# A change to a kernel

A Trainium2 kernel in raw Bass. Each change is traced through the code before it is run; then its result is given, and at the end why.

## The inputs

From the reference program:

~~~python
D_MODEL = 2048
BATCH = 1
SEQ = 256
DEPTH = 1
MEM_LEN = 256
GRID_W = 64
N_MIXERS = 4
GROUP_W = D_MODEL // N_MIXERS
ML_HEADS = 4
ML_DH = GROUP_W // ML_HEADS
ML_CHUNK = 64
ML_CONV = 3
HG_HEADS = 4
HG_DK = GROUP_W // HG_HEADS
HG_CHUNK = 16
FN_GROUPS = 4
FN_CH = GROUP_W // FN_GROUPS
NA_HEADS = 8
NA_DH = GROUP_W // NA_HEADS
NA_KH = 8
NA_KW = 16
XA_HEADS = 4
XA_DH = D_MODEL // XA_HEADS
MOE_GROUPS = 4
MOE_PER_GROUP = 8
MOE_EXPERTS = MOE_GROUPS * MOE_PER_GROUP
MOE_TOPK = 2
MOE_FF = D_MODEL // 4
MOE_BLOCK = 128
EPS = 1e-6
F32 = jnp.float32
IN_SIZES = (GROUP_W, GROUP_W, GROUP_W, GROUP_W, 4 * ML_HEADS,
            GROUP_W, GROUP_W, GROUP_W, GROUP_W, GROUP_W,
            GROUP_W,
            GROUP_W, GROUP_W, GROUP_W)
IN_W = 13 * GROUP_W + 4 * ML_HEADS
kernel_name = 'hybrid_parallel_heads_hmoe_encoder'
_drawn_inputs = setup_inputs
def setup_inputs(seed: int = 0) -> dict:
    key = jax.random.key(seed)
    ks = jax.random.split(key, 24)
    nrm = lambda k, shape, scale: jax.random.normal(k, shape, F32) * scale
    gain = lambda k, shape: 1.0 + 0.02 * jax.random.normal(k, shape, F32)
    gate_base = jnp.tile(jnp.concatenate([jnp.zeros((ML_HEADS,), F32), jnp.linspace(3.0, 6.0, ML_HEADS, dtype=F32)]), 2)
    dsc = D_MODEL ** -0.5
    return {
        'x': nrm(ks[0], (BATCH, SEQ, D_MODEL), 1.0),
        'mem': nrm(ks[1], (BATCH, MEM_LEN, D_MODEL), 1.0),
        'norm_mix': gain(ks[2], (DEPTH, D_MODEL)),
        'norm_cross': gain(ks[3], (DEPTH, D_MODEL)),
        'norm_ffn': gain(ks[4], (DEPTH, D_MODEL)),
        'norm_final': gain(ks[5], (D_MODEL,)),
        'norm_mem': gain(ks[6], (D_MODEL,)),
        'w_in': nrm(ks[7], (DEPTH, D_MODEL, IN_W), dsc),
        'mlstm_conv': nrm(ks[8], (DEPTH, ML_CONV, 2 * GROUP_W), ML_CONV ** -0.5),
        'mlstm_gate_bias': gate_base[None, :] + nrm(ks[9], (DEPTH, 4 * ML_HEADS), 0.1),
        'hgrn_lower_bound': nrm(ks[10], (DEPTH, GROUP_W), 0.1),
        'na_rpb': nrm(ks[11], (DEPTH, NA_HEADS, 2 * NA_KH - 1, 2 * NA_KW - 1), 0.05),
        'group_gain': gain(ks[12], (DEPTH, D_MODEL)),
        'w_out': nrm(ks[13], (DEPTH, D_MODEL, D_MODEL), dsc),
        'xa_wq': nrm(ks[14], (DEPTH, D_MODEL, D_MODEL), dsc),
        'xa_wk': nrm(ks[15], (DEPTH, D_MODEL, D_MODEL), dsc),
        'xa_wv': nrm(ks[16], (DEPTH, D_MODEL, D_MODEL), dsc),
        'xa_wo': nrm(ks[17], (DEPTH, D_MODEL, D_MODEL), dsc),
        'moe_router_group': nrm(ks[18], (DEPTH, D_MODEL, MOE_GROUPS), dsc),
        'moe_router_expert': nrm(ks[19], (DEPTH, D_MODEL, MOE_EXPERTS), dsc),
        'moe_w1': nrm(ks[20], (DEPTH, MOE_EXPERTS, D_MODEL, MOE_FF), dsc),
        'moe_w3': nrm(ks[21], (DEPTH, MOE_EXPERTS, D_MODEL, MOE_FF), dsc),
        'moe_w2': nrm(ks[22], (DEPTH, MOE_EXPERTS, MOE_FF, D_MODEL), MOE_FF ** -0.5),
    }
def setup_inputs(seed=0):
    import zlib
    import numpy as np
    out = dict(_drawn_inputs(seed))
    spreads = {}
    factors = {'norm_cross': 8.0, 'norm_final': 7.543, 'norm_mem': 8.0, 'na_rpb': 2.695, 'norm_ffn': 8.0}
    for name, (base, spread) in spreads.items():
        noise = np.random.default_rng([zlib.crc32(name.encode()), seed]).standard_normal(out[name].shape)
        drawn = base * np.exp(spread * noise) if base else spread * noise
        out[name] = jnp.asarray(drawn.astype(out[name].dtype))
    for name, factor in factors.items():
        out[name] = (out[name] * factor).astype(out[name].dtype)
    return out
~~~

## The kernel

This version passes the check below. Parts that the changes do not touch are left out, as marked.

~~~python
from contextlib import ExitStack
import numpy as np
import concourse.bass as bass
from concourse import mybir
ALU = mybir.AluOpType
ACT = mybir.ActivationFunctionType
AX = mybir.AxisListType
F32 = mybir.dt.float32
I32 = mybir.dt.int32
U32 = mybir.dt.uint32
U8 = mybir.dt.uint8
F32R = mybir.dt.float32r
P = 128
D = 2048
KT = D // P
T = 256
NT = T // P
GW = 512
NH = 4
CH = 4
# ... lines 21 to 23 left out
NE = 32
NG = 4
PG = NE // NG
ECH = 4
UNIT = 2
IN_PARTS = (10, 11)
LAST = ((0, 512), (512, 512), (1024, 512), (1536, 256), (1792, 256))
# ... lines 31 to 33 left out
EPS = 1e-6
GRID_W = 64
NA_H = 8
NA_D = 64
# ... lines 38 to 44 left out
W_IN = [
# ... lines 46 to 57 left out
TURN_BANK = (4, 7, 5, 6)
# ... lines 59 to 81 left out
    before = (c[:, None] < c[None, :]) * 1.0
# ... lines 83 to 118 left out
def load_order():
    order = []
# ... lines 121 to 149 left out
def program(nc, ins, out, dbg=None):
    dbg = dbg or {}
    with ExitStack() as ctx:
# ... lines 153 to 157 left out
        arena = Arena(sb("arena", [P, 202 * 256]))
        extra = Arena(sb("extra", [P, 16 * 256]))
        def at_r(name, kib, shape):
            return nc.alloc_sbuf_tensor_at(name, shape, F32R, offset=base + int(kib * 1024))
# ... lines 162 to 166 left out
        st = sb("stats", [P, 64])
        hmask = sb("hmask", [P, 2 * (HG_LEVELS - 1) * P], U8).rearrange("p (d l t) -> p d l t", d=2, t=P)
        ps = ctx.enter_context(nc.psum_tensor("ps", [P, 8, 512], F32))
# ... lines 170 to 173 left out
        split = {G_IN: (at_r("x_hi", 64, [P, KT, T]), at_r("x_lo", 48, [P, KT, T])),
# ... lines 175 to 177 left out
                 G_XO: (at_r("o_hi", 136, [P, KT, T]), at_r("o_lo", 64, [P, KT, T]))}
        xT = arena(48, KT, T)
        mem = arena(144.25, NT, D)
        y = arena(80, NT, D)
        kT = arena(64, KT, T)
        x0 = arena(112, NT, D)
        x_t, mem_t = arena(80, KT, T), arena(80, KT, T)
        squared = arena(160.25, D)
        v = arena(112, NT, D)
# ... lines 187 to 190 left out
        for n in ("mo", "hq", "hff", "hfb", "hi", "hg", "fu", "nq", "nk", "nv"):
            a_form = n in ("mo", "hi", "hg", "nv")
# ... lines 193 to 223 left out
        htmp = [arena(180.25, NH, T), arena(184.25, NH, T)]
        hone = arena(188.25, T)
        nbias = [arena(189.25, 2, T), arena(191.25, 2, T)]
        ns, npr, npt = arena(148.25, 2, T), arena(150.25, 2, T), arena(152.25, 2, NT, P)
        qT = arena(80, KT, T)
# ... lines 229 to 237 stand in the diff
        sg, hT = arena(201.5, ECH, EB), arena(201, ECH, EB)
        up_ev = arena(52, 2, FF)
        wr = arena(101.5, KT, 36)
        rt = arena(97.5, 1024)
        routec = arena(96, 2 * P + 3 * EB + 2)
        before, ones = routec[:, 0:P], routec[:, P:2 * P]
# ... lines 244 to 259 left out
        assert r_at[0] >= 512
        rank1, weight = small(NE, NT), small(NE, NT)
        count, blocks, blk_in, blk_at, rtmp = [small(NE) for _ in range(5)]
        egrp, gsum, ggate, vdif, w0, w1, negm, over_rank = [small(NT) for _ in range(8)]
# ... lines 264 to 277 stand in the diff
            return unit_of[(n, m, first)] % len(slot_kib) if isinstance(n, int) and n < NE else last_units[(m, first)]
        def piece(n, m, i, many=1):
            kib = slot_kib[slot_of(n, m, i)] + 8 * (i % UNIT)
            home, kib = (arena, kib) if kib < 202 else (extra, kib - 202)
            return home(kib, many * ECH, FF) if m < 2 else home(kib, many, D) if many > 1 else home(kib, D)
        def last_weights(b):
            w = LAST[b][1]
# ... lines 285 to 291 stand in the diff
            if len(shape) == 2:
                return vv.rearrange("p (a b) -> p a b", b=shape[1])
            if len(shape) == 3:
                return vv.rearrange("p (a b c) -> p a b c", b=shape[1], c=shape[2])
            return vv
        S = {}
        for n in ["xt_in0", "xt_in1", "x0_in", "x_in", "mem_in", "mem_t_in", "front_in", "cmix_in", "cdft_in", "cmask_in", "wg_in",
                  "bias_in0", "bias_in1", "wr_in", "fgain_in", "out_done",
# ... lines 300 to 303 left out
                  "ml_w", "ml_sw", "ml_pv", "ml_den", "ml_y", "fn_pe", "fn_act", "fn_dve", "yv_mo", "yv_sq", "yv_dve", "yv_ln", "yv_exp",
                  "hp_act", "hp_dve", "h_sub", "h_exp", "h_mulq", "h_mulk", "h_pe", "h_cp", "h_o", "h_oev",
                  "na_s", "na_m", "na_max", "na_p", "na_r", "na_t", "na_tev", "na_o", "na_y", "y_done",
                  "xs_pe", "xs_max", "xs_p", "xs_diag", "xs_t", "xs_tev", "xs_o", "xs_oa", "xs_od",
# ... lines 308 to 314 stand in the diff
        block = ctx.enter_context(nc.Block())
        w_src = {G_WK: "xa_wk", G_WV: "xa_wv", G_WO: "w_out", G_WQ: "xa_wq", G_XO: "xa_wo"}
        g1, g3, g2 = ins["moe_w1"][0], ins["moe_w3"][0], ins["moe_w2"][0]
        def split_chunk(g, i):
            return g * NCH + i, w_hi[0 if g < G_WO else 1]
        def dense_chunk(g, i):
            if g < G_IN:
                w, c0 = ins["w_in"][0], W_IN[g][2]
            else:
                base = G_IN + 4 * ((g - G_IN) // 4)
                w, c0 = ins[w_src[base]][0], 512 * (g - base)
            return w[i * CH * P:(i + 1) * CH * P, c0:c0 + 512].rearrange("(c p) n -> p c n", p=P)
        def of_expert(w, e):
            return w[e] if isinstance(e, int) else w[bass.ds(e, 1)].rearrange("a k n -> (a k) n")
        def expert_rows(e, m, i, many):
            if m < 2:
                return of_expert((g1, g3)[m], e).rearrange("(p k) n -> p k n", k=KT)[:, ECH * i:ECH * (i + many), :]
            rows_ = of_expert(g2, e).rearrange("(p c) d -> p c d", c=ECH)
            return rows_[:, i:i + many, :] if many > 1 else rows_[:, i, :]
        @block.sync
        def _(sp):
# ... lines 336 to 364 left out
            used = ("up_used0", "up_used1", "dn_used")
            def load_unit(at):
                n, m, i = order[at]
                parts, many = (2, 1) if at in IN_PARTS else (1, UNIT)
                for k in range(parts):
                    if at >= len(slot_kib):
                        was_n, was_m, was_i = order[at - len(slot_kib)]
                        sp.wait_ge(S[used[was_m]], was_n * ECH + was_i + (k + 1 if parts == 2 else UNIT))
                    sp.dma_start(piece(n, m, i + k, many), expert_rows(n, m, i + k, many)).then_inc(s_slot[at % len(slot_kib)], 16)
            def load_over(e, n):
                sp.wait_ge(S["dn_used"], n * ECH - ECH)
                sp.wait_ge(S["last_dn"], len(LAST))
                for m in range(3):
                    for i in range(0, ECH, UNIT):
                        sp.dma_start(piece(n, m, i, UNIT), expert_rows(e, m, i, UNIT)).then_inc(s_slot[slot_of(n, m, i)], 16)
# ... lines 380 to 383 left out
                load_dense(g)
            with nc.allow_non_contiguous_dma(reason="router columns"):
                sp.dma_start(wr[:, :, 0:NG], ins["moe_router_group"][0].rearrange("(c p) n -> p c n", p=P)).then_inc(S["wr_in"], 16)
                sp.dma_start(wr[:, :, NG:], ins["moe_router_expert"][0].rearrange("(c p) n -> p c n", p=P)).then_inc(S["wr_in"], 16)
# ... lines 388 to 404 stand in the diff
                if at >= len(order) - 2:
                    was_n, was_m, was_i = order[at - len(slot_kib)]
                    sp.wait_ge(S[used[was_m]], was_n * ECH + was_i + UNIT)
# ... lines 408 to 414 stand in the diff
                    sp.wait_ge(S["fin_dve"], k * NT + (j + 1))
                    sp.wait_ge(S["fin_act"], k * NT + (j + 1))
                    sp.dma_start(out[0, j * P:(j + 1) * P, :], hg[:, j, :]).then_inc(S["out_done"], 16)
            sp.wait_ge(S["tab_dve"], 1)
# ... lines 419 to 427 left out
        def _(pool):
# ... lines 429 to 440 left out
            def gained(j):
                nc.gpsimd.tensor_tensor(hg[:, j, 0:1024], h[:, j, 0:1024], fgain[:, 0:1024], ALU.mult).then_inc(S["f_gain"], 1)
            pool.wait_ge(S["fgain_in"], 16)
            for j in range(NT):
                pool.wait_ge(S["last_add"], NT + j + 1)
# ... lines 446 to 448 left out
            with pool.Fori(0, OVB) as b:
                with pool.If(b < nov):
                    for q in (0, 2):
                        pool.wait_ge(S["c_add"], b * 4 + (4 * (NE - 1) + q + 1))
                        gained(DONE[q][1])
        @block.tensor
        def _(pe):
            mm = nc.tensor.matmul
            def turn(n, src, part=range(KT // 2)):
                for kk in part:
                    if kk >= 2:
                        pe.wait_ge(S["tp_act" if kk % 2 == 0 else "tp_dve"], kk // 2)
                    o_ = bank(4 + kk % 2, 2, NT, P)
# ... lines 462 to 466 left out
            def turn_split(n, src, part=range(KT // 2)):
                for kk in part:
# ... lines 469 to 472 left out
                    o_ = bank(TURN_BANK[kk % 4], 2, NT, P)
# ... lines 474 to 485 left out
            def dense_split(g, feature_major, act, part=range(NCH)):
                b0 = 2 * (g % 2)
                a_hi, a_lo = act
                for i in part:
# ... lines 490 to 493 left out
                    for c in range(CH):
# ... lines 495 to 498 left out
                        if feature_major:
                            for n in range(4):
                                o_ = ps[:, b0 + n // 2, (n % 2) * T:(n % 2 + 1) * T]
# ... lines 502 to 505 left out
                        else:
                            for j in range(NT):
                                o_, rows_ = ps[:, b0 + j, :], slice(j * P, (j + 1) * P)
# ... lines 509 to 550 left out
            def ml_values(hd):
                for w in range(2):
# ... lines 553 to 556 left out
                    o_ = bank(7 if w == 0 else 5, NT, P + 1)
# ... lines 558 to 619 left out
            for s in range(2 * HG_LEVELS):
# ... lines 621 to 629 left out
                for hd in range(NH):
                    if lev < HG_LEVELS - 2:
                        for u in range(NT):
                            for half in range(2):
                                own = slice(half * 64, half * 64 + 64)
                                t_ = qk[:, hd, u * P + half * 64:u * P + half * 64 + 64]
                                last = mm(bank(b0 + u, NH, P)[own, hd, own], t_, t_, start=True, stop=True)
                    elif lev < HG_LEVELS - 1:
                        for u in range(NT):
                            t_ = qk[:, hd, u * P:(u + 1) * P]
# ... lines 640 to 753 left out
            def last_stream(j, i):
                g, (a_hi, a_lo) = G_XO + 3, split[G_XO]
                n_split, hi_ring = split_chunk(g, i)
                o_, rows_ = ps[:, 2 * (g % 2) + j, :], slice(j * P, (j + 1) * P)
# ... lines 758 to 791 left out
            for n in range(4):
# ... lines 793 to 802 left out
                elif n < 3:
# ... lines 804 to 813 left out
            o_ = bank(7, 3, NE)
            for at, left, j, first, done in ((0, before, 0, True, True), (1, before, 1, True, False), (1, ones, 0, False, True),
                                             (2, ones, 0, True, False), (2, ones, 1, False, True)):
                for own in HALVES:
                    last = mm(o_[own, at, :], left[:, own], hit[:, j, :], start=first, stop=done)
            last.then_inc(S["r_pe"], 1)
            def gather(n):
# ... lines 821 to 823 left out
                elif isinstance(n, int) and n == 1:
                    pe.wait_ge(S["xe_dve"], 1)
                else:
                    pe.wait_ge(S["pick_all"], n - 1 if isinstance(n, int) else n)
# ... lines 828 to 831 left out
            def rank_rows(n):
                if not isinstance(n, int):
                    pe.wait_ge(S["xe_dve"], n + 1)
                elif n + 1 < NE:
                    pe.wait_ge(S["xe_dve"], n + 2)
                else:
                    pe.wait_ge(S["pick_all"], n)
                for j in range(NT):
                    of = rank1[:, n, j:j + 1] if isinstance(n, int) else over_rank[:, j:j + 1]
                    last = mm(ps[:, 5, j * P:(j + 1) * P], of.to_broadcast([P, P]), ident, start=True, stop=True)
# ... lines 842 to 856 stand in the diff
                last.then_inc(S["up_used0" if m == 0 else "up_used1"], 1)
            def sums(n):
                if not (isinstance(n, int) and n == 0):
                    pe.wait_ge(S["e_h"], n)
                for m in range(2):
                    pe.wait_ge(S["ev_g" if m == 0 else "ev_u"], n + 1)
                    for c in range(ECH):
                        for own in HALVES:
                            last = mm(bank(2 + m, ECH, EB)[own, c, :], up_ev[:, m, c * P + own.start:c * P + own.stop], stack,
                                      start=True, stop=True)
                    last.then_inc(S["sum_g" if m == 0 else "sum_u"], 1)
            def down(n, i):
                if i == 0:
                    pe.wait_ge(S["e_h"], n + 1)
# ... lines 871 to 877 stand in the diff
                last.then_inc(S["dn_used"], 1)
            def comb(n, q, b0=6, behind=0, at=None):
                u, j = (q // 2, q % 2) if at is None else at
                if q == 0:
                    pe.wait_ge(S["pick_all"], n + 1)
                    pe.wait_ge(S["ev_lo"], n + 1 if isinstance(n, int) else n)
                if not isinstance(n, int):
                    pe.wait_ge(S["c_add"], n * 4 + (q - behind - 4))
                elif 4 * n + q > behind:
                    pe.wait_ge(S["c_add"], n * 4 + (q - behind))
                for part in (d_hi, d_lo):
                    for b in range(2):
                        rows_ = slice(EB * (2 * u + b), EB * (2 * u + b + 1))
                        last = mm(ps[:, b0 + b, :], pick[rows_, j * P:(j + 1) * P], part[rows_, :],
                                  start=(part is d_hi), stop=(part is d_lo))
                last.then_inc(S["c_pe"], 1)
            def products(n):
                sums(n)
                rank_rows(n)
                for i in range(ECH):
                    down(n, i)
            def block_n(n, back, par, then=True, counts=False):
# ... lines 900 to 906 left out
                for i in range(ECH):
# ... lines 908 to 910 left out
                for i in range(ECH):
# ... lines 912 to 915 left out
                products(n)
                for q in range(4):
                    comb(n, q, 6 - 6 * (q % 2), 1, DONE[q])
            gather(0)
            block_n(0, None, 0)
# ... lines 921 to 935 stand in the diff
                last.then_inc(S["last_dn"], 1)
# ... lines 937 to 951 stand in the diff
            for b in range(1, len(LAST)):
                last_products(b)
                for j in range(NT):
                    last_comb(b - 1, j)
            for j in range(NT):
                last_comb(len(LAST) - 1, j)
            pe.wait_ge(S["tab_dve"], 1)
            nov = pe.value_load(table[0:1, 96:97], min_val=0, max_val=OVB)
            with pe.Fori(0, OVB) as b:
                with pe.If(b < nov):
                    pe.wait_ge(S["c_add"], b * 4 + (4 * NE - 4))
                    pe.wait_ge(S["last_add"], NT * len(LAST))
# ... lines 964 to 967 left out
        def _(act):
            fn = nc.scalar.activation
            steps, calls = [0], [0]
            def step(ins_):
                steps[0] += 1
                ins_.then_inc(S["act_step"], 1)
                act.wait_ge(S["act_step"], steps[0])
            def sqrt_table():
                fn(st[:, 60:61], ident[:, 0:1], ACT.Sqrt)
            def exp_table():
                fn(st[:, 60:61], ident[:, 0:1], ACT.Exp)
            def squares(src, to):
                sqrt_table()
                step(fn(to, src[:, 0, :], ACT.Square, accum_out=st[:, 0:1]))
                fn(to, src[:, 1, :], ACT.Square, accum_out=st[:, 1:2]).then_inc(S["sq_act"], 1)
            def rsqrt(w):
                calls[0] += 1
                act.wait_ge(S["var_dve"], calls[0])
                fn(st[:, 16:16 + w], st[:, 8:8 + w], ACT.Sqrt).then_inc(S["rs_act"], 1)
            def turned(n, dst, gain, part=range(KT // 2)):
                for kk in part[::2]:
                    act.wait_ge(S["tp_pe"], n * (KT // 2) + kk + 1)
                    for u in range(2):
                        k = 2 * kk + u
                        last = fn(dst[:, k, :], ps[:, 4 + kk % 2, u * T:(u + 1) * T], ACT.Copy, scale=cols[:, gain * KT + k:gain * KT + k + 1])
                    last.then_inc(S["tp_act"], 1)
            def turned_hi(n, dst, gain, part=range(KT // 2)):
                for kk in part:
                    act.wait_ge(S["ts_pe"], n * (KT // 2) + kk + 1)
                    for u in range(2):
                        k = 2 * kk + u
                        last = fn(dst[:, k, :], ps[:, TURN_BANK[kk % 4], u * T:(u + 1) * T], ACT.Copy, scale=cols[:, gain * KT + k:gain * KT + k + 1])
# ... lines 1000 to 1005 left out
            def high(g, part):
                for i in part:
# ... lines 1008 to 1011 left out
                    for u in range(2):
                        fn(hi_ring[(2 * n + u) % 4][:], ring_a[i][:, 2 * u:2 * u + 2, :], ACT.Copy).then_inc(S["w_hi"], 1)
            def dense_out(g, dst, scale=1.0):
# ... lines 1015 to 1017 left out
                fn(dst, ps[:, 2 * (g % 2), :] if len(dst.shape) == 2 else bank(2 * (g % 2), NH, P), ACT.Copy, scale=scale).then_inc(S["proj_a"], 1)
# ... lines 1019 to 1069 left out
            def memory_hi(part):
                for n in part:
                    act.wait_ge(S["m_gain"], n + 1)
                    fn(split["mem"][0][:, CH * n:CH * (n + 1), :], mem_t[:, CH * n:CH * (n + 1), :], ACT.Copy).then_inc(S["m_hi"], 1)
            gates_f = [flat(buf[name]) for name in ("hff", "hfb")]
            for g in range(G_IN + 1):
# ... lines 1076 to 1100 left out
                if g == G_IN - 1:
                    memory_hi((2, 3))
                    act.wait_ge(S["fn_pe"], 1)
                    fn(fa[:, 0].rearrange("p g c n -> p (g c n)"), flat(ps[:, 4:6, :]), ACT.Copy).then_inc(S["fn_act"], 1)
                    high(g, (2,))
                    act.wait_ge(S["yv_mo"], 1)
                    for j in range(NT):
                        fn(ysq[:, j, :], yml[:, j, :], ACT.Square, accum_out=st[:, j:j + 1]).then_inc(S["yv_sq"], 1)
# ... lines 1109 to 1119 left out
                    fn(yfn[:, 0, :], ps[:, 6, :], ACT.Copy).then_inc(S["fn_act"], 1)
# ... lines 1121 to 1123 left out
                    for j in range(NT):
                        fn(ysq[:, j, :], yfn[:, j, :], ACT.Square, accum_out=st[:, 2 + j:3 + j]).then_inc(S["yv_sq"], 1)
# ... lines 1126 to 1147 left out
            fn(y[:, 0, GW:2 * GW], ps[:, 4, :], ACT.Copy).then_inc(S["h_oev"], 1)
            for m in range(NA_H // 2 * NT):
# ... lines 1150 to 1155 left out
                for u in range(2):
                    fn(npr[:, u, :], ns[:, u, :], ACT.Exp, bias=st[:, 52 + u:53 + u], accum_out=st[:, 54 + u:55 + u]).then_inc(S["na_p"], 1)
# ... lines 1158 to 1162 left out
                fn(npt.rearrange("p u s t -> p (u s t)"), ps[:, 5, :], ACT.Copy).then_inc(S["na_tev"], 1)
# ... lines 1164 to 1194 left out
            def xa_exp(hd):
# ... lines 1196 to 1198 left out
                for j in range(NT):
                    fn(xp[hd][:, j, :], bank(4 + hd, NT, T)[:, j, :], ACT.Exp, bias=st[:, 52 + j:53 + j], scale=st[:, 62 + j:63 + j],
                       accum_out=st[:, 54 + j:55 + j]).then_inc(S["xs_p"], 1)
            def xa_turned(hd):
                act.wait_ge(S["xs_t"], hd + 1)
                fn(flat(xpt[hd]), ps[:, 4 + hd, :], ACT.Copy).then_inc(S["xs_tev"], 1)
            def xa_out_hi(hd):
                b0 = 2 - 2 * (hd % 2)
                act.wait_ge(S["xs_o"], hd + 1)
                fn(split[G_XO][0][:, 4 * hd:4 * hd + 4, :].rearrange("p c t -> p (c t)"), flat(ps[:, b0:b0 + 2, :]), ACT.Copy).then_inc(S["xs_oa"], 1)
# ... lines 1209 to 1228 left out
            def part_square(n, j):
                fn(arena(200, 512), h[:, j, GW * n:GW * (n + 1)], ACT.Square, accum_out=st[:, 44 + 4 * j + n:45 + 4 * j + n]).then_inc(S["sq_part"], 1)
# ... lines 1231 to 1250 left out
            def root_of(j):
                calls[0] += 1
                act.wait_ge(S["var_dve"], calls[0])
                fn(st[:, 16 + j:17 + j], st[:, 8 + j:9 + j], ACT.Sqrt).then_inc(S["rs_act"], 1)
            def normalised(j):
                act.wait_ge(S["rms_dve"], 2 + j)
                fn(hn[:, j, :], h[:, j, :], ACT.Copy, scale=st[:, 40 + j:41 + j]).then_inc(S["hn_act"], 1)
# ... lines 1258 to 1272 left out
            for j in range(NT):
                step(fn(gexp, logit[:, j, 0:NG], ACT.Exp, bias=negm[:, j:j + 1], scale=st[:, 40 + j:41 + j], accum_out=gsum[:, j:j + 1]))
            act.wait_ge(S["r_dve"], 3)
            fn(vdif, vdif, ACT.Exp).then_inc(S["r_act"], 1)
            def up_out(n, m):
                act.wait_ge(S["up_used0" if m == 0 else "up_used1"], n * ECH + ECH)
                if not (isinstance(n, int) and n == 0):
                    act.wait_ge(S["sum_g" if m == 0 else "sum_u"], n)
                fn(up_ev[:, m, :].rearrange("p (c q) -> p c q", c=ECH), ps[:, m, :].rearrange("p (q c) -> p c q", c=ECH), ACT.Copy).then_inc(S["ev_g" if m == 0 else "ev_u"], 1)
            def silu(n):
# ... lines 1283 to 1285 left out
                fn(flat(sg), flat(bank(2, ECH, EB)), ACT.Silu).then_inc(S["e_sg"], 1)
            def down_out():
                fn(d_hi[:], ps[:, 4, :], ACT.Copy).then_inc(S["ev_d"], 1)
            def block_n(n, back):
                if back is not None:
                    silu(back)
                if back is not None:
                    act.wait_ge(S["dn_used"], back * ECH + ECH)
                    if not (isinstance(back, int) and back == 0):
                        act.wait_ge(S["c_pe"], back * 4)
# ... lines 1296 to 1298 left out
            def root(j, k):
                act.wait_ge(S["f_var"], k * NT + (j + 1))
                fn(st[:, 16 + j:17 + j], st[:, 8 + j:9 + j], ACT.Sqrt).then_inc(S["f_root"], 1)
            def scaled(j, k):
                act.wait_ge(S["f_inv"], k * NT + (j + 1))
                act.wait_ge(S["f_gain"], k * NT + (j + 1))
                fn(hg[:, j, 0:1024], hg[:, j, 0:1024], ACT.Copy, scale=st[:, 24 + j:25 + j]).then_inc(S["fin_act"], 1)
# ... lines 1306 to 1333 stand in the diff
                sqrt_table()
                act.wait_ge(S["dn_used"], n * ECH)
                act.wait_ge(S["c_pe"], n * 4 - 4)
                act.wait_ge(S["last_pe"], NT * len(LAST))
                down_out()
                def square(q):
                    u, j = DONE[q]
                    act.wait_ge(S["c_add"], n * 4 + (q - 3))
                    if q == 0:
                        act.wait_ge(S["f_root"], k * NT)
                    else:
                        act.wait_ge(S["f_sq"], k * 4 + (q - 4))
                    fn(sq_out, h[:, j, 1024 * u:1024 * (u + 1)], ACT.Square, accum_out=st[:, 44 + q:45 + q]).then_inc(S["f_sq"], 1)
                square(0)
                square(1)
                root(0, k)
# ... lines 1350 to 1352 left out
                root(1, k)
# ... lines 1354 to 1364 left out
            with act.Fori(0, OVB) as b:
                with act.If(b < nov):
# ... lines 1367 to 1370 left out
                    fn(st[:, 60:61], ident[:, 0:1], ACT.Copy)
        @block.vector
        def _(dve):
            V = nc.vector
            steps, calls, norms = [0], [0], [0]
            def step(ins_):
                steps[0] += 1
                ins_.then_inc(S["dve_step"], 1)
                dve.wait_ge(S["dve_step"], steps[0])
            def rsqrt(w, inv):
                calls[0] += 1
                ss, var, root, r, t_ = st[:, 0:w], st[:, 8:8 + w], st[:, 16:16 + w], st[:, 24:24 + w], st[:, 32:32 + w]
                V.tensor_scalar(var, ss, inv, EPS, ALU.mult, ALU.add).then_inc(S["var_dve"], 1)
# ... lines 1384 to 1414 left out
            def low(g, part):
                for i in part:
                    n, hi_ring = split_chunk(g, i)
                    for u in range(2):
                        dve.wait_ge(S["w_hi"], 2 * n + u + 1)
                        V.tensor_tensor(w_lo[i][:, 2 * u:2 * u + 2, :], ring_a[i][:, 2 * u:2 * u + 2, :],
                                        hi_ring[(2 * n + u) % 4][:].bitcast(F32), ALU.subtract).then_inc(S["w_lo"], 1)
# ... lines 1422 to 1447 left out
            def beside(g):
# ... lines 1449 to 1454 left out
                if g in (1, 2):
# ... lines 1456 to 1461 left out
                    for c in range(NH):
                        o_, i_ = buf[dst][:, c, 1:T], buf[raw][:, c, 0:T - 1]
                        last = V.scalar_tensor_tensor(o_, i_, tap(0, c), o_, ALU.mult, ALU.add)
                    step(last)
                    for c in range(NH):
                        o_, i_ = buf[dst][:, c, 0:T - 1], buf[raw][:, c, 1:T]
# ... lines 1468 to 1529 left out
            def log_decay(w):
# ... lines 1531 to 1533 left out
                V.tensor_tensor(flat(htmp[w]), flat(he[w]), f, ALU.subtract).then_inc(S["hp_dve"], 1)
            def memory_rows(part):
                for n in part:
                    at = mem_t[:, CH * n:CH * (n + 1), :]
                    V.tensor_tensor(at, at, bc_mid(mem_rms, CH), ALU.mult).then_inc(S["m_rows"], 1)
            def memory_gains(part):
                for n in part:
                    at = mem_t[:, CH * n:CH * (n + 1), :]
                    dve.wait_ge(S["m_rows"], n + 1)
                    V.tensor_tensor(at, at, bc_last(cols[:, 3 * KT + CH * n:3 * KT + CH * (n + 1)], T), ALU.mult).then_inc(S["m_gain"], 1)
            def memory_lo(part):
                hi, lo = split["mem"]
                for n in part:
                    ks = slice(CH * n, CH * (n + 1))
                    dve.wait_ge(S["m_hi"], n + 1)
                    V.scalar_tensor_tensor(lo[:, ks, :], mem_t[:, ks, :], 1.0, hi[:, ks, :].bitcast(F32), ALU.mult, ALU.subtract).then_inc(S["m_lo"], 1)
            for g in range(G_IN + 1):
# ... lines 1551 to 1584 left out
                if g == G_IN - 1:
# ... lines 1586 to 1597 left out
                    V.tensor_scalar(st[:, 8:12], st[:, 0:4], 1.0 / GW, EPS, ALU.mult, ALU.add).then_inc(S["yv_dve"], 1)
# ... lines 1599 to 1606 left out
            for w in range(2):
                for c in range(NH):
                    o_, i_ = hb[w][:, c, :], he[w][:, c, :]
                    if w == 1:
                        o_, i_ = o_[:, ::-1], i_[:, ::-1]
# ... lines 1612 to 1620 left out
            def decay(s):
# ... lines 1622 to 1627 left out
                if w == 0:
                    V.tensor_tensor(e0_, mid, b0_, ALU.subtract)
                    V.tensor_tensor(e1_, b1_, mid, ALU.subtract).then_inc(S["h_sub"], 1)
                else:
                    V.tensor_tensor(e0_, b0_, mid, ALU.subtract)
                    V.tensor_tensor(e1_, mid, b1_, ALU.subtract).then_inc(S["h_sub"], 1)
# ... lines 1634 to 1641 left out
            def scores(s):
# ... lines 1643 to 1646 left out
                if lev == HG_LEVELS - 1:
                    o_ = decay_to[:, w, :, P:2 * P] if w == 0 else decay_to[:, w, :, 0:P]
                    V.tensor_copy(o_, bank(b0, NH, P)).then_inc(S["h_cp"], 1)
# ... lines 1650 to 1656 left out
            def first_norms():
                var, r, t_ = st[:, 8:12], st[:, 24:28], st[:, 32:36]
# ... lines 1659 to 1689 left out
            def newton(w):
                calls[0] += 1
                dve.wait_ge(S["rs_act"], calls[0])
                var, root, r, t_ = st[:, 8:8 + w], st[:, 16:16 + w], st[:, 24:24 + w], st[:, 32:32 + w]
# ... lines 1694 to 1697 left out
            def head_squares():
# ... lines 1699 to 1702 left out
                V.tensor_scalar(st[:, 8:8 + NT * NH], st[:, 0:NT * NH], 1.0 / P, EPS, ALU.mult, ALU.add).then_inc(S["var_dve"], 1)
# ... lines 1704 to 1710 left out
                step(V.tensor_tensor(yh, yh, buf["hg"], ALU.mult))
            def group_squares(m):
# ... lines 1713 to 1716 left out
                V.tensor_scalar(st[:, 8:8 + NT], st[:, 0:NT], 1.0 / GW, EPS, ALU.mult, ALU.add).then_inc(S["var_dve"], 1)
# ... lines 1718 to 1723 left out
            for m in range(NA_H // 2 * NT):
# ... lines 1725 to 1744 left out
                V.reciprocal(st[:, 44:46], st[:, 54:56]).then_inc(S["na_r"], 1)
# ... lines 1746 to 1748 left out
                for u in range(2):
                    c0 = 3 * GW + (2 * i + u) * NA_D
                    V.tensor_scalar(y[:, j, c0:c0 + NA_D], bank(6, 2, NA_D)[:, u, :], st[:, 44 + u:45 + u], None, ALU.mult).then_inc(S["na_y"], 1)
# ... lines 1752 to 1796 left out
            def xa_out_lo(hd):
# ... lines 1798 to 1800 left out
                V.tensor_tensor(heads(split[G_XO][1]), flat(ps[:, b0:b0 + 2, :]), heads(split[G_XO][0]).bitcast(F32),
                                ALU.subtract).then_inc(S["xs_od"], 1)
# ... lines 1803 to 1826 left out
            def last_add(j):
# ... lines 1828 to 1836 left out
            def variance_of(j):
                dve.wait_ge(S["sq_part"], 7 + j)
                step(V.tensor_reduce(st[:, j:j + 1], st[:, 44 + 4 * j:48 + 4 * j], AX.X, ALU.add))
                V.tensor_scalar(st[:, 8 + j:9 + j], st[:, j:j + 1], 1.0 / D, EPS, ALU.mult, ALU.add).then_inc(S["var_dve"], 1)
            def inverse_of(j):
                calls[0] += 1
                var, root, r, t_ = (st[:, c + j:c + j + 1] for c in (8, 16, 24, 32))
# ... lines 1844 to 1847 left out
                V.scalar_tensor_tensor(st[:, 40 + j:41 + j], t_, 1.5, r, ALU.add, ALU.mult).then_inc(S["rms_dve"], 1)
# ... lines 1849 to 1895 left out
            def tokens(n, par):
                dve.wait_ge(S["g_pe"], n + 1)
                if not isinstance(n, int):
                    dve.wait_ge(S["up_used1"], n * ECH - ECH)
                elif n >= 2:
                    dve.wait_ge(S["up_used1"], (n - 1) * ECH)
# ... lines 1902 to 1931 left out
            step(V.tensor_reduce(eid, rtmp, AX.X, ALU.add))
            step(V.tensor_scalar(eid, eid, float(NE - 1), None, ALU.min))
            step(V.tensor_tensor(blk_at, blk_in, blocks, ALU.subtract))
            step(V.tensor_scalar(rtmp, iota[:, 0:NE], eid, None, ALU.is_equal))
            step(V.tensor_tensor(rtmp, rtmp, blk_at, ALU.mult))
            step(V.tensor_reduce(first, rtmp, AX.X, ALU.add))
            step(V.tensor_tensor(first, iotap, first, ALU.subtract))
            step(V.tensor_scalar(first, first, float(EB), float(EB), ALU.mult, ALU.add))
            for k, col_ in enumerate((eid, first)):
                last = V.tensor_scalar(ov_rhs[:, k, :], ident[:, 0:OVB], col_, None, ALU.mult)
            last.then_inc(S["r_dve"], 1)
            def gating(n, past=False):
                dve.wait_ge(S["e_sg"], n + 1)
                dve.wait_ge(S["sum_u"], n + 1)
                if past:
                    dve.wait_ge(S["last_dn"], len(LAST))
                if not (isinstance(n, int) and n == 0):
                    dve.wait_ge(S["dn_used"], n * ECH - ECH if past else n * ECH)
                V.tensor_tensor(flat(hT), flat(bank(3, ECH, EB)), flat(sg), ALU.mult).then_inc(S["e_h"], 1)
            def picked(n, past=False):
                dve.wait_ge(S["row_pe"], n + 1)
                if not (isinstance(n, int) and n == 0):
                    dve.wait_ge(S["c_add"], n * 4 - 4 if past else n * 4)
                V.tensor_scalar(pick[:], ps[:, 5, 0:T], row1, None, ALU.is_equal).then_inc(S["pick_all"], 1)
            def down_lo(n, past=False):
                dve.wait_ge(S["ev_d"], n if past else n + 1)
                if not (isinstance(n, int) and n == 0):
                    dve.wait_ge(S["c_pe"], n * 4 - 4 if past else n * 4)
                V.tensor_tensor(d_lo[:], ps[:, 4, :], d_hi[:].bitcast(F32), ALU.subtract).then_inc(S["ev_lo"], 1)
            def add(n, e, q, b0=6, at=None):
                u, j = (q // 2, q % 2) if at is None else at
                hv = h[:, j, 1024 * u:1024 * (u + 1)]
                dve.wait_ge(S["c_pe"], n * 4 + (q + 1 if at is None else q - 3))
                V.scalar_tensor_tensor(hv, flat(ps[:, b0:b0 + 2, :]), weight_of(e, j), hv, ALU.mult, ALU.add).then_inc(S["c_add"], 1)
# ... lines 1966 to 1975 left out
            def inverse(j, k, step_f):
                var, root, r, t_ = (st[:, c + j:c + j + 1] for c in (8, 16, 24, 32))
                dve.wait_ge(S["f_root"], k * NT + (j + 1))
                step_f(V.reciprocal(r, root))
                step_f(V.tensor_tensor(t_, r, r, ALU.mult))
                step_f(V.scalar_tensor_tensor(t_, t_, -0.5, var, ALU.mult, ALU.mult))
# ... lines 1982 to 2013 stand in the diff
                picked(n, True)
                dve.wait_ge(S["last_pe"], NT * len(LAST))
                down_lo(n, True)
                def variance(j):
                    dve.wait_ge(S["f_sq"], k * 4 + (2 * j - 2))
                    step_f(V.tensor_tensor(st[:, j:j + 1], st[:, 44 + 2 * j:45 + 2 * j], st[:, 45 + 2 * j:46 + 2 * j], ALU.add))
                    V.tensor_scalar(st[:, 8 + j:9 + j], st[:, j:j + 1], 1.0 / D, EPS, ALU.mult, ALU.add).then_inc(S["f_var"], 1)
                n_step = [0]
                def step_f(ins_):
                    n_step[0] += 1
                    ins_.then_inc(S["f_step"], 1)
                    dve.wait_ge(S["f_step"], k * (2 * 4) + (n_step[0] - 8))
# ... lines 2026 to 2029 left out
                inverse(0, k, step_f)
                variance(1)
                inverse(1, k, step_f)
# ... lines 2033 to 2047 left out
            with dve.Fori(0, OVB) as b:
                with dve.If(b < nov):
                    n = b + NE
                    e = dve.value_load(table[0:1, bass.ds(b + 32, 1)], min_val=0, max_val=NE - 1)
                    V.tensor_scalar(over_rank, ranks_of(e), over_first[:, bass.ds(b, 1)], None, ALU.subtract).then_inc(S["over_dve"], 1)
# ... lines 2053 to 2078 left out
~~~

## The check

Each version is built for the chip and then run in the instruction-level simulator with its race detector on. The run must end, and the outputs must be finite and agree with the reference within bounds. A version can fail by a data race, a semaphore race, a deadlock, NaN or inf, wrong values, a read of memory that it has not written, or a refusal by the build. The simulator fills memory that was never written with NaN and refuses most reads of bytes that still belong to an earlier tile.

## Change 1, to the kernel above

~~~diff
--- before.py
+++ after.py
@@ -229,9 +229,9 @@
         xp = [arena(128 + 2 * i, NT, T) for i in range(XA_H)]
         xpt = [arena(192 + 2 * i, NT, T) for i in range(XA_H)]
         d_hi, d_lo, pick = at_r("d_hi", 101.5, [P, 512]), at_r("d_lo", 97.5, [P, 512]), at_r("pick", 200, [P, T])
-        fgain, sq_out = arena(56, D), arena(152, 1024)
+        fgain, sq_out = arena(56, D), extra(0, 1024)
         hn = arena(64, NT, D)
-        hg = arena(120, NT, D)
+        hg = arena(80, NT, D)
         DONE = ((0, 0), (1, 0), (0, 1), (1, 1))
         sel = arena(103.5, NT, EB)
         xe = [arena(48, KT, EB), arena(50, KT, EB)]
@@ -264,14 +264,21 @@
         goh4 = small(NT, 4)
         eid, first, gexp = small(1), small(1), small(4)
         ov_rhs, over_first = small(2, OVB), small(OVB)
-        slot_kib = [kib + 8 * k for kib in (202, 104, 120, 152, 184, 80, 16, 32, 136, 168) for k in range(0, 2, UNIT)]
+        slot_kib = [kib + 8 * k for kib in (104, 120, 202, 80, 136, 152, 168, 184, 16, 32) for k in range(0, 2, UNIT)]
         order = load_order()
         unit_of = {unit: at for at, unit in enumerate(order)}
         loads = [0] * len(slot_kib)
         landed = []
+        def whole(at):
+            first = at % len(slot_kib)
+            return at % 2 == 0 and 2 * len(slot_kib) <= at < len(order) - 6 and slot_kib[first + 1] == slot_kib[first] + 16
         for at in range(len(order)):
-            loads[at % len(slot_kib)] += 2 if at in IN_PARTS else 0 if at >= len(order) - 2 else 1
-            landed.append(loads[at % len(slot_kib)])
+            k = at % len(slot_kib)
+            if whole(at - at % 2):
+                k -= at % 2
+            if not (at % 2 and whole(at - 1)):
+                loads[k] += 2 if at in IN_PARTS else 0 if at >= len(order) - 2 else 1
+            landed.append((k, loads[k]))
         last_units = {unit[1:]: unit_of[unit] % len(slot_kib) for unit in order if unit[0] == NE - 1}
         def slot_of(n, m, i):
             first = i - i % UNIT
@@ -285,7 +292,8 @@
             kib = slot_kib[(len(order) - 2 + (b > 1)) % len(slot_kib)] + (0, 8, 0, 8, 12)[b]
             home, kib = (arena, kib) if kib < 202 else (extra, kib - 202)
             return home(kib, ECH, w)
-        last_hi, last_lo = [d_hi, at_r("last_hi", 156, [P, 512])], [d_lo, at_r("last_lo", 158, [P, 512])]
+        last_d = [arena(136 + 2 * b, LAST[b][1]) for b in range(len(LAST))]
+        last_pick, LAST_BANK, PARTS = arena(200, T), (4, 5, 2, 3, 4), (2, len(LAST))
         def bank(b, *shape):
             w = int(np.prod(shape))
             vv = ps[:, b, 0:w]
@@ -308,7 +316,7 @@
                   "sq_part", "rms_dve", "hn_act", "sel_dve", "over_dve",
                   "xo_half", "r_pe", "r_dve", "r_act", "g_pe", "xt_dve", "row_pe", "tab_dve",
                   "xe_dve", "up_used0", "up_used1", "dn_used", "ev_g", "ev_u", "sum_g", "sum_u", "e_sg", "e_h",
-                  "ev_d", "ev_lo", "last_lo", "pick_all", "c_pe", "c_add", "last_in0", "last_in1", "last_in2", "last_in3", "last_in4", "last_dn", "last_d", "last_pe", "last_add", "last_sq", "f_step", "f_sq", "f_var", "f_root", "f_inv", "f_gain", "fin_dve", "fin_act"]:
+                  "ev_d", "ev_lo", "pick_all", "c_pe", "c_add", "last_in0", "last_in1", "last_in2", "last_in3", "last_in4", "last_dn", "last_d", "last_pe", "last_add", "last_sq", "f_step", "f_sq", "f_var", "f_root", "f_inv", "f_gain", "fin_dve", "fin_act"]:
             S[n] = sem(n)
         s_ring = [sem(f"ring_a{i}") for i in range(RING_A)]
         s_slot = [sem(f"slot{k}") for k in range(len(slot_kib))]
@@ -388,17 +396,18 @@
             sp.dma_start(routec, ins["c_route"]).then_inc(S["wr_in"], 16)
             for g in range(G_WQ + 1, G_XO + 2):
                 load_dense(g)
-            load_unit(0)
+            load_unit(2)
             sp.wait_ge(S["xs_o"], XA_H)
             for m in range(2):
                 load_dense(G_XO + 2 + m)
-                for at in (2 * m + 1, 2 * m + 2):
+                for at in ((0, 1), (3, 5, 7))[m]:
                     load_unit(at)
-            load_unit(5)
             sp.wait_ge(S["chunk_used"], (G_XO + 3) * NCH + 2)
-            load_unit(6)
+            load_unit(8)
             sp.wait_ge(S["chunk_used"], (G_XO + 4) * NCH)
-            for at in range(7, len(order)):
+            for at in (4, 6, 9):
+                load_unit(at)
+            for at in range(len(slot_kib), len(order)):
                 if order[at] == (3, 0, 0):
                     sp.wait_ge(S["r_pe"], 1)
                     sp.dma_start(fgain, ins["norm_final"].rearrange("(a d) -> a d", a=1).to_broadcast([P, D])).then_inc(S["fgain_in"], 16)
@@ -408,7 +417,12 @@
                     for b in (0, 1) if at == len(order) - 2 else (2, 3, 4):
                         c0, w = LAST[b]
                         sp.dma_start(last_weights(b), of_expert(g2, NE - 1).rearrange("(p c) d -> p c d", c=ECH)[:, :, c0:c0 + w]).then_inc(S[f"last_in{b}"], 16)
-                else:
+                elif whole(at):
+                    was_n, was_m, was_i = order[at + 1 - len(slot_kib)]
+                    sp.wait_ge(S[used[was_m]], was_n * ECH + was_i + UNIT)
+                    n, m, _ = order[at]
+                    sp.dma_start(piece(n, m, 0, ECH), expert_rows(n, m, 0, ECH)).then_inc(s_slot[at % len(slot_kib)], 16)
+                elif not (at % 2 and whole(at - 1)):
                     load_unit(at)
             def store(k):
                 for j in range(NT):
@@ -842,15 +856,16 @@
                 last.then_inc(S["row_pe"], 1)
             def arrived(n, m, i):
                 if isinstance(n, int) and n < NE:
-                    return 16 * landed[unit_of[(n, m, i - i % UNIT)]]
-                return (n + (1 - NE + loads[slot_of(n, m, i)])) * 16
+                    k, times = landed[unit_of[(n, m, i - i % UNIT)]]
+                    return s_slot[k], 16 * times
+                return s_slot[slot_of(n, m, i)], (n + (1 - NE + loads[slot_of(n, m, i)])) * 16
             def up(n, m, i, par):
                 if i == 0:
                     if m == 0:
                         pe.wait_ge(S["xe_dve"], n + 1)
                     if not (isinstance(n, int) and n == 0):
                         pe.wait_ge(S["ev_g" if m == 0 else "ev_u"], n)
-                pe.wait_ge(s_slot[slot_of(n, m, i)], arrived(n, m, i))
+                pe.wait_ge(*arrived(n, m, i))
                 for c in range(ECH):
                     last = mm(ps[EB * c:EB * (c + 1), m, :], xe[par][:, ECH * i + c, :], piece(n, m, i)[:, c, :],
                               start=(i == 0), stop=(i == ECH - 1))
@@ -871,7 +886,7 @@
                     if not (isinstance(n, int) and n == 0):
                         pe.wait_ge(S["ev_d"], n if isinstance(n, int) else n - 1)
                         pe.wait_ge(S["ev_lo"], n if isinstance(n, int) else n - 1)
-                pe.wait_ge(s_slot[slot_of(n, 2, i)], arrived(n, 2, i))
+                pe.wait_ge(*arrived(n, 2, i))
                 for b in range(4):
                     last = mm(ps[EB * b:EB * (b + 1), 4, :], hT[:, i, :], piece(n, 2, i)[:, b * 512:(b + 1) * 512],
                               start=(i == 0), stop=(i == ECH - 1))
@@ -921,15 +936,15 @@
             for n in range(1, NE):
                 block_n(n, n - 1, n % 2, then=(n < NE - 1), counts=(n == 1))
             def last_products(b):
-                bank_, w = 4 + b % 2, LAST[b][1]
+                bank_, w = LAST_BANK[b], LAST[b][1]
                 if b == 0:
                     pe.wait_ge(S["e_h"], NE)
                     pe.wait_ge(S["ev_d"], NE - 1)
                     pe.wait_ge(S["ev_lo"], NE - 1)
                 elif b == 1:
                     pe.wait_ge(S["pick_all"], NE)
-                else:
-                    pe.wait_ge(S["last_lo"], b - 1)
+                elif b == 4:
+                    pe.wait_ge(S["last_d"], 1)
                 pe.wait_ge(S[f"last_in{b}"], 16)
                 for i in range(ECH):
                     last = mm(ps[EB * i:EB * (i + 1), bank_, 0:w], hT[:, i, :], last_weights(b)[:, i, :], start=True, stop=True)
@@ -937,15 +952,14 @@
             def last_comb(b, j):
                 w = LAST[b][1]
                 if j == 0:
-                    pe.wait_ge(S["last_lo"], b + 1)
+                    pe.wait_ge(S["last_d"], b + 1)
                 if b == 0:
                     pe.wait_ge(S["pick_all"], NE)
                     pe.wait_ge(S["c_add"], 4 * NE - 4)
                 elif b >= 2:
                     pe.wait_ge(S["last_add"], NT * (b - 2) + j + 1)
-                o_, left = ps[:, 6 - 6 * (b % 2) + j, 0:w], pick[:, j * P:(j + 1) * P]
-                mm(o_, left, last_hi[b % 2][:, 0:w], start=True, stop=False)
-                mm(o_, left, last_lo[b % 2][:, 0:w], start=False, stop=True).then_inc(S["last_pe"], 1)
+                o_, left = ps[:, 6 - 6 * (b % 2) + j, 0:w], last_pick[:, j * P:(j + 1) * P]
+                mm(o_, left, last_d[b], start=True, stop=True).then_inc(S["last_pe"], 1)
             sums(NE - 1)
             rank_rows(NE - 1)
             last_products(0)
@@ -1306,28 +1320,26 @@
             def last_out(b):
                 w = LAST[b][1]
                 act.wait_ge(S["last_dn"], b + 1)
-                if b == 0:
-                    act.wait_ge(S["c_pe"], 4 * NE - 4)
-                elif b >= 2:
-                    act.wait_ge(S["last_pe"], NT * (b - 1))
-                fn(last_hi[b % 2][:, 0:w], ps[:, 4 + b % 2, 0:w], ACT.Copy).then_inc(S["last_d"], 1)
-            def last_squares(b):
-                c0, w = LAST[b]
-                for j in range(NT):
-                    act.wait_ge(S["last_add"], NT * b + j + 1)
-                    if NT * b + j:
-                        act.wait_ge(S["last_sq"], NT * b + j)
-                    fn(sq_out[:, 0:w], h[:, j, c0:c0 + w], ACT.Square, accum_out=st[:, 44 + 5 * j + b:45 + 5 * j + b]).then_inc(S["last_sq"], 1)
+                fn(last_d[b], ps[:, LAST_BANK[b], 0:w], ACT.Copy).then_inc(S["last_d"], 1)
+            def last_square(u, j):
+                act.wait_ge(S["last_add"], NT * (PARTS[u] - 1) + j + 1)
+                if NT * u + j:
+                    act.wait_ge(S["last_sq"], NT * u + j)
+                fn(sq_out, h[:, j, 1024 * u:1024 * (u + 1)], ACT.Square, accum_out=st[:, 44 + 2 * j + u:45 + 2 * j + u]).then_inc(S["last_sq"], 1)
             def last_n():
                 silu(NE - 1)
                 sqrt_table()
-                last_out(0)
-                for b in range(1, len(LAST)):
+                for b in range(4):
                     last_out(b)
-                    last_squares(b - 1)
-                last_squares(len(LAST) - 1)
+                last_square(0, 0)
+                last_out(4)
+                last_square(0, 1)
+                last_square(1, 0)
+                last_square(1, 1)
+                act.wait_ge(S["f_var"], NT)
+                fn(st[:, 16:18], st[:, 8:10], ACT.Sqrt).then_inc(S["f_root"], 2)
+                act.wait_ge(S["f_inv"], NT)
                 for j in range(NT):
-                    root(j, 0)
                     scaled(j, 0)
             def finish_n(n, k):
                 silu(n)
@@ -1982,32 +1994,27 @@
                 V.scalar_tensor_tensor(r, t_, 1.5, r, ALU.add, ALU.mult).then_inc(S["f_inv"], 1)
                 dve.wait_ge(S["f_inv"], k * NT + (j + 1))
                 V.scalar_tensor_tensor(hg[:, j, 1024:], h[:, j, 1024:], r, fgain[:, 1024:], ALU.mult, ALU.mult).then_inc(S["fin_dve"], 1)
-            def low_part(b):
-                w = LAST[b][1]
-                dve.wait_ge(S["last_d"], b + 1)
-                if b == 0:
-                    dve.wait_ge(S["c_pe"], 4 * NE - 4)
-                elif b >= 2:
-                    dve.wait_ge(S["last_pe"], NT * (b - 1))
-                V.tensor_tensor(last_lo[b % 2][:, 0:w], ps[:, 4 + b % 2, 0:w], last_hi[b % 2][:, 0:w].bitcast(F32), ALU.subtract).then_inc(S["last_lo"], 1)
             def last_n():
                 gating(NE - 1)
                 picked(NE - 1)
-                low_part(0)
                 for b, (c0, w) in enumerate(LAST):
-                    if b + 1 < len(LAST):
-                        low_part(b + 1)
                     for j in range(NT):
                         hv = h[:, j, c0:c0 + w]
                         dve.wait_ge(S["last_pe"], NT * b + j + 1)
                         V.scalar_tensor_tensor(hv, ps[:, 6 - 6 * (b % 2) + j, 0:w], weight_of(NE - 1, j), hv, ALU.mult, ALU.add).then_inc(S["last_add"], 1)
+                var, root, r, t_ = (st[:, c:c + NT] for c in (8, 16, 24, 32))
+                dve.wait_ge(S["last_sq"], 2 * NT)
+                step(V.tensor_reduce(st[:, 0:NT], st[:, 44:44 + 2 * NT].rearrange("p (j u) -> p j u", u=2), AX.X, ALU.add))
+                V.tensor_scalar(var, st[:, 0:NT], 1.0 / D, EPS, ALU.mult, ALU.add).then_inc(S["f_var"], 2)
+                dve.wait_ge(S["f_root"], NT)
+                step(V.reciprocal(r, root))
+                step(V.tensor_tensor(t_, r, r, ALU.mult))
+                step(V.scalar_tensor_tensor(t_, t_, -0.5, var, ALU.mult, ALU.mult))
+                V.scalar_tensor_tensor(r, t_, 1.5, r, ALU.add, ALU.mult).then_inc(S["f_inv"], 2)
+                dve.wait_ge(S["f_inv"], NT)
+                dve.wait_ge(S["fgain_in"], 16)
                 for j in range(NT):
-                    dve.wait_ge(S["last_sq"], NT * (len(LAST) - 1) + j + 1)
-                    step(V.tensor_reduce(st[:, j:j + 1], st[:, 44 + 5 * j:49 + 5 * j], AX.X, ALU.add))
-                    V.tensor_scalar(st[:, 8 + j:9 + j], st[:, j:j + 1], 1.0 / D, EPS, ALU.mult, ALU.add).then_inc(S["f_var"], 1)
-                    if j == 0:
-                        dve.wait_ge(S["fgain_in"], 16)
-                    inverse(j, 0, step)
+                    V.scalar_tensor_tensor(hg[:, j, 1024:], h[:, j, 1024:], st[:, 24 + j:25 + j], fgain[:, 1024:], ALU.mult, ALU.mult).then_inc(S["fin_dve"], 1)
             def finish_n(n, e, k):
                 gating(n, True)
                 dve.wait_ge(S["last_add"], NT * len(LAST))
~~~

### Trace

1. Hunks in order.
 - `sq_out` moves 152 → `extra(0, 1024)`; `hg` moves 120 → 80 KiB.
 - `slot_kib` is permuted. `whole(at)` merges two unit loads into one, and `landed` holds (semaphore index, count).
 - `last_hi`/`last_lo` become five fp32 buffers `last_d` at 136, 138, 140, 142, 144. `last_pick` is an fp32 view at 200. `LAST_BANK = (4, 5, 2, 3, 4)`.
 - Semaphore `last_lo` is dropped.
 - sync: first loads run 2, 0, 1, 3, 5, 7, 8, 4, 6, 9, then merged loads.
 - tensor: `arrived` returns a pair, `last_products` gets new banks and waits, `last_comb` becomes one fp32 matmul.
 - scalar: `last_out` loses its `c_pe` and `last_pe` waits, squares go to four of 1024 columns, one Sqrt increments by 2.
 - vector: `low_part` is removed; the inverse is batched, with increments of 2.

2. Slots. UNIT is 2, so there are ten slots of 16 KiB: 0..9 = 104, 120, 202, 80, 136, 152, 168, 184, 16, 32. With 32·3·2 = 192 units, units 190 and 191 land in slots 0 and 1. `last_weights` then uses 104 and 112 for b = 0, 1, and 120, 128, 132 for b = 2, 3, 4. Widths of 8, 8, 8, 4, 4 KiB end at 136. No overlap with `last_d` at 136.

3. First loads. Does any address load before it is free? 202 still goes first (unit 2), 104 and 120 follow `xs_o`, and 80, 152, 184 follow the second `load_dense`. 16 follows `chunk_used` +2; 136, 168, 32 follow the last `chunk_used`. The old list put the same addresses behind the same waits.

4. Merged counts. `whole` holds for even at from 20 to 184 where the next slot is 16 KiB higher: pairs 0/1, 4/5, 6/7, 8/9. For at=20, `loads[0]` goes 3 → 4 (1 + 2 from IN_PARTS + 1) and unit 21 records (0, 4). The DMA adds 16 to `s_slot[0]` once. Both uses wait for 64. For at=184, slot 4 is counted once. Units 186 to 189 return to their own semaphores: slot 7 had 7, 17, then 187, so 3. Counts match the issued DMAs.

5. Merged shape. For m<2 `piece(n, m, 0, ECH)` is [P, 16, 512], 32 KiB, and the source rows are 0:16. For m=2 it is [P, 4, 2048]. Both fill the adjacent pair. The wait takes `order[at+1-10]` only; it covers the even slot too if units come as (n,m,0),(n,m,2). `load_order` is left out, so this adjacency cannot be confirmed from printed lines.

6. PSUM in the tail. Banks 2 and 3 held the sums of expert 31. Could `last_products(2)` overwrite them before a read? `last_products(0)` waited for `e_h` ≥ 32, and `gating` increments that after `e_sg`, so silu's read of bank 2 and gating's read of bank 3 are over. Bank 5 has `pick_all` ≥ 32. Bank 4 for b=4 has `last_d` ≥ 1, so the copy of b=0 is over. The four i outputs sit in separate 32-row quadrants; the Trainium skill's PSUM page makes the zero region bank × quadrant, so each `start=True` leaves the others alone.

7. `last_d` and removed waits. The old `c_pe` waits guarded `d_hi` and `d_lo`, which combs of expert 30 read. `last_d` does not share those bytes. Its 136 slot held units up to 184, or 185 beside it. Those were read before `last_dn` reaches 1, since the Trainium skill's TensorE page has matmuls complete in program order. Each b has its own buffer, so no reuse wait is needed. b=4 ends at 145.

8. The comb matmul. Both operands are fp32, K=128, N at most 512, one bank. `pick` holds 0 or 1, so the view at 200 reads exact values; `pick_all` ≥ 32 orders it. Banks 6/7 and 0/1 alternate, and b≥2 waits `last_add` for b-2. fp32 replaces the hi/lo pair without loss.

9. Deadlock by hand. Scalar issues outs 0 to 3, then square(0,0) waiting `last_add` 2·1+0+1 = 3. Tensor issues products 0, 1, comb 0, products 2, comb 1, products 3, comb 2, products 4, combs 3, 4. Out 3 needs only products 3. Square(0,0) needs comb(1,0), which needs `last_d` 2, already issued. Products 4 needs comb 2, hence `last_d` 3. Out 4 follows and comb 4 needs it. Squares (1,0) and (1,1) wait 9 and 10. No cycle.

10. Statistics. Accumulators are 44+2j+u, so 44..47; the reduce over `(j u)` gives j sums. `last_sq` ≥ 4 precedes it. `f_var`, `f_root`, `f_inv` each rise by 2 and their waits are for 2, except that `scaled(0, 0)` waits `f_inv` for 1 behind the wait for 2; later k·NT counts keep their base. Is an increment of 2 on a compute instruction refused? The Trainium skill's overview says compute semaphores go by 1, as against 16 for DMA. No printed builder check rejects 2, so a small doubt remains.

11. `hg` at 80..96 ends where `routec` begins. Slot 3's last unit is 183 and slot 2's is 182; `last_add` ≥ 3 for the first `gained` or square comes after all their reads. Scalar scales columns 0:1024 behind `f_gain` and `f_inv`; vector writes 1024: behind `f_inv` and `fgain_in`. `finish_n` reuses `sq_out` after `f_root` ≥ 2, which lies behind `last_sq` ≥ 4.

12. Overflow loads. `load_over` waits only `last_dn` ≥ 5 before writing expert 31's slots. If these are units 186 to 191, the addresses are 168, 184, 16, 32, 104, 120: clear of 136. If `load_order` puts expert 31's first up units at 184 and 185, slot 4 would be refilled at 136 while combs 3 and 4 read `last_d`. That needs nov > 0 as well, and no earlier store in the left-out lines. It stays open.

13. Forecast. The riskiest new accesses are `last_d` at 136 and the reused banks 2 and 3; `last_dn` and `e_h` ≥ 32 close them on the main path. The remaining doubts are the hidden load order (a data race in the overflow path) and the increment of 2. A pass is likelier.

Verdict before the run: it passes the check (chance of passing: 68 in 100).

### Result

The version read memory that it had not written, or went out of bounds.

~~~text
RuntimeError: Attempt to read data for sbuf tensor arena (id: 6) accessed memory that's potentially conflicting with
  - pick_73 (line 161, 
~~~

## Trying a fix

The message refuses a read through tensor `arena` because its bytes belong to `pick_73`; line 161 is the allocating `return` inside `at_r`, and the rest is cut off. `picked(NE - 1)` writes `pick[:]`, the F32R tensor allocated at 200 KiB. The changed `last_comb` then takes `left` from `last_pick = arena(200, T)`, the same 1 KiB under another tensor. The wait for `pick_all` orders the accesses in time, but does not make `arena` the owner of those bytes. Step 8 checked only values and order. The repair can read `pick` itself as fp32, as `d_hi[:].bitcast(F32)` does. Changing the view serves every `last_comb` and leaves `picked` and the ordinary combs alone. `last_d` and `hg` are each written and read through one arena, and `sq_out` is only written, so they need no such change.

~~~diff
--- before.py
+++ after.py
@@ -294,5 +294,5 @@
             return home(kib, ECH, w)
         last_d = [arena(136 + 2 * b, LAST[b][1]) for b in range(len(LAST))]
-        last_pick, LAST_BANK, PARTS = arena(200, T), (4, 5, 2, 3, 4), (2, len(LAST))
+        last_pick, LAST_BANK, PARTS = pick[:].bitcast(F32), (4, 5, 2, 3, 4), (2, len(LAST))
         def bank(b, *shape):
             w = int(np.prod(shape))
~~~

The bitcast keeps the tensor that `picked` wrote and changes only the dtype, so the ownership refusal should go. Both operands of `last_comb` stay fp32 and the 0 or 1 values are unchanged. No address, count or wait moves. The remaining risk is a fault the stop hid: the combs and statistics after it, or the overflow loads whose slots depend on the left-out `load_order`. The waits printed for these look complete, so a pass is likely. Chance of passing: 86 in 100.

The patched version passed the check.

The run confirms that reading `pick` under its own name ends the refusal; the patched version was not run on a chip. Address, bytes and waits are unchanged, so the patch only quiets the ownership check while the program does the same as before. It gives up nothing of the change, and no printed line needs the same mend. "Step 8 checked only values and order" is false: it also checked "K=128, N at most 512, one bank".

## Why change 1 failed

The check's statement that the simulator refuses most reads of bytes that still belong to an earlier tile decides the case, together with the message. Before the change `left` was `pick[:, j * P:(j + 1) * P]`, so writer and reader shared one tensor. `pe.wait_ge(S["pick_all"], NE)` orders write before read in both versions; from the code, then, only the checker objects.

The trace in hindsight. Step 8 went wrong. It says "the view at 200 reads exact values; `pick_all` ≥ 32 orders it". It took a second name for the same address as a legal way to read and never asked under which tensor the bytes had been written. The check's own wording supplies the rule, and `down_lo` shows the accepted fp32 view of an F32R tensor. Step 13 is false where it gives the hidden load order and the increment of 2 as the remaining doubts: the view at 200 was a further one.

Step 12 says that `load_over` waits only `last_dn`; it also waits `dn_used` to `n * ECH - ECH`. The overlap it left open stands unchanged in the patched version, as does the increment of 2 from step 10. The simulator accepted the increment there. The pass does not settle the overlap: the printed lines show neither the load order nor whether the overflow path ran. Neither is settled for a chip.

The recounts in steps 2, 4 and 7 hold: weights end at 136, `loads[0]` reaches 4 at unit 20, and `last_d` ends at 145.

To carry over. When a change replaces a tensor operand by a view of another allocation at the same address, check that the last writer used that same tensor; a semaphore that orders the bytes does not satisfy this simulator's ownership check, while a `bitcast` of the written tensor did here.
